# A change to a kernel

A Trainium2 kernel in raw Bass. Each change is traced through the code before it is run; then its result is given, and at the end why.

## The inputs

From the reference program:

~~~python
D_MODEL = 1024
BATCH = 1
SEQ = 256
DEPTH = 4
HEAD_DIM = 128
N_HEADS = D_MODEL // HEAD_DIM
N_DIFF_HEADS = D_MODEL // (2 * HEAD_DIM)
D_FF = 2816
ROPE_THETA = 500000.0
ROT_DIM = HEAD_DIM // 4
Q_BLOCK = 128
N_MIXERS = 3
EPS = 1e-6
NEG = -1e30
SB_NEG = -1e4
N_SB = (DEPTH + 2) // 3
N_DIFF = (DEPTH + 1) // 3
N_FOX = DEPTH // 3
kernel_name = "hybrid_sb_diff_fox_macaron"
F32 = jnp.float32
_drawn_inputs = setup_inputs
def setup_inputs(seed: int = 0) -> dict:
    key = jax.random.key(seed)
    ks = jax.random.split(key, 13)
    D, F = D_MODEL, D_FF
    x = jax.random.normal(ks[0], (BATCH, SEQ, D), F32)
    norm_g = 1.0 + 0.02 * jax.random.normal(ks[1], (DEPTH, 3, D), F32)
    final_g = 1.0 + 0.02 * jax.random.normal(ks[2], (D,), F32)
    ffn_w_gate = jax.random.normal(ks[3], (DEPTH, 2, D, F), F32) * D ** -0.5
    ffn_w_up = jax.random.normal(ks[4], (DEPTH, 2, D, F), F32) * D ** -0.5
    ffn_w_down = jax.random.normal(ks[5], (DEPTH, 2, F, D), F32) * F ** -0.5
    w_qkv = jax.random.normal(ks[6], (DEPTH, D, 3 * D), F32) * D ** -0.5
    w_o = jax.random.normal(ks[7], (DEPTH, D, D), F32) * D ** -0.5
    diff_lambda = 0.1 * jax.random.normal(ks[8], (N_DIFF, 4, HEAD_DIM), F32)
    diff_subln_g = 1.0 + 0.02 * jax.random.normal(ks[9], (N_DIFF, 2 * HEAD_DIM), F32)
    fox_w_f = jax.random.normal(ks[10], (N_FOX, D, N_HEADS), F32) * 0.5 * D ** -0.5
    fox_b_f = 2.0 + 0.1 * jax.random.normal(ks[11], (N_FOX, N_HEADS), F32)
    return {"x": x, "norm_g": norm_g, "final_g": final_g,
            "ffn_w_gate": ffn_w_gate, "ffn_w_up": ffn_w_up, "ffn_w_down": ffn_w_down,
            "w_qkv": w_qkv, "w_o": w_o,
            "diff_lambda": diff_lambda, "diff_subln_g": diff_subln_g,
            "fox_w_f": fox_w_f, "fox_b_f": fox_b_f}
def setup_inputs(seed=0):
    import zlib
    import numpy as np
    out = dict(_drawn_inputs(seed))
    spreads = {}
    factors = {'final_g': 7.805, 'diff_subln_g': 14.876, 'fox_b_f': 31.064, 'fox_w_f': 8.0}
    for name, (base, spread) in spreads.items():
        noise = np.random.default_rng([zlib.crc32(name.encode()), seed]).standard_normal(out[name].shape)
        drawn = base * np.exp(spread * noise) if base else spread * noise
        out[name] = __import__('jax').numpy.asarray(drawn.astype(out[name].dtype))
    for name, factor in factors.items():
        out[name] = (out[name] * factor).astype(out[name].dtype)
    return out
~~~

## The kernel

This version passes the check below. Parts that the changes do not touch are left out, as marked.

~~~python
import math
from contextlib import ExitStack
import numpy as np
import concourse.bass as bass
from concourse import mybir
F32 = mybir.dt.float32
F32R = mybir.dt.float32r
ALU = mybir.AluOpType
ACT = mybir.ActivationFunctionType
AX_X = mybir.AxisListType.X
P = 128
D, T, FF, DEPTH = 1024, 256, 2816, 4
HD = 128
DT = D // P
TB = T // P
COLS = 256
CHUNK = DT * COLS
HALF = CHUNK // 2
UNITS = FF // COLS
PAIRS = D // COLS
FFN_CHUNKS = 3 * UNITS
ATT_CHUNKS = 4 * PAIRS
CHUNKS = DEPTH * (2 * FFN_CHUNKS + ATT_CHUNKS)
NORMS = 3 * DEPTH + 1
V_BANK = 2, 3, 2, 0
APART = 1, 2, 0, 3
BANKS = 4
HALF_D = D // 2
FIRST_KS = DT // 2
PEELED = 4
CONSTS = 7
IDLE_TURNS = 8
RAW = 3
RING = 6
SCALE = HD ** -0.5
EPS = 1e-6
NEG = -1e30
TRI = T + P
ROWS = slice(0, P), slice(P, TRI)
STICK, DIFF, FOX = range(3)
KINDS = [i % 3 for i in range(DEPTH)]
LAM_INIT = 0.8 - 0.6 * math.exp(-0.3 * KINDS.index(DIFF))
ROT = 32
C_ONES, C_IDENT, C_LATER, C_CUM = 0, 128, 256, 384
C_STRICT_T, C_CAUSAL, C_COS, C_SIN = 640, 1024, 1408, 1664
C_END = 1920
HALVES_SWAPPED = [(i + ROT // 2) % ROT for i in range(ROT)]
ATT_ORDER = ([("v", 0), ("v", 1), ("q", 0), ("k", 0), ("v", 2), ("v", 3), ("q", 1), ("k", 1)]
             + [x for j in range(2, PAIRS) for x in (("q", j), ("k", j), ("o", j - 2))]
             + [("o", PAIRS - 2), ("o", PAIRS - 1)])
FFN_ORDER = ([("top", 0), ("bottom", 0)]
# ... lines 52 to 82 left out
def trunk(nc, stream, x_in, gains, consts, lam_in, subln_in, wf_in, bf_in, final_in, out):
    with ExitStack() as ctx:
        def sb(name, shape, dt=F32):
            return ctx.enter_context(nc.sbuf_tensor(name, shape, dt))
        def sem(name):
            return ctx.enter_context(nc.semaphore(name))
        raw = sb("raw", [P, RAW, CHUNK])
        w_hi = sb("w_hi", [P, RING, CHUNK], F32R)
        w_lo = sb("w_lo", [P, RING, CHUNK], F32R)
        x = sb("x", [P, TB, D])
        xg = sb("xg", [P, 2, DT, T], F32R)
        m_hi = sb("m_hi", [P, 4, T], F32R)
        m_lo = sb("m_lo", [P, 4, T], F32R)
        scratch = sb("scratch", [P, 4, 2 * TRI])
        wide = sb("wide", [P, DT, TRI])
        v = sb("v", [P, TB, D])
        q_t = sb("q_t", [P, 2, T])
        k_t = sb("k_t", [P, 2, T])
        w_t = sb("w_t", [P, 2, TRI])
        cst = sb("cst", [P, C_END])
        gain = sb("gain", [P, NORMS, DT])
        r_row = sb("r_row", [P, T])
        r_diag = sb("r_diag", [P, T])
        sums = sb("sums", [P, 2, TB])
        final_gain = sb("final_gain", [P, D])
        mean = sb("mean", [P, TB])
        r_col = sb("r_col", [P, TB])
# ... lines 110 to 118 left out
        lam_q = sb("lam_q", [P, 4])
# ... lines 120 to 122 left out
        subln = sb("subln", [P, 2])
# ... lines 124 to 127 left out
        bf = sb("bf", [P, 8])
        fg = sb("fg", [P, 4, TB, 8])
        cum_col = sb("cum_col", [P, TB, 8])
        acc = ctx.enter_context(nc.psum_tensor("acc", [P, 4, 512], F32))
        work = ctx.enter_context(nc.psum_tensor("work", [P, 4, 512], F32))
        raw_loaded = [sem(f"raw_loaded{i}") for i in range(RAW)]
        ident_loaded, const_loaded, gain_loaded = sem("ident_loaded"), sem("const_loaded"), sem("gain_loaded")
        x_loaded = sem("x_loaded0"), sem("x_loaded1")
        hi_ready = sem("hi_ready")
        lo_ready = sem("lo_ready")
        top_used = sem("top_used")
# ... lines 139 to 141 left out
        xg_hi_ready, xg_ready = sem("xg_hi_ready"), sem("xg_ready")
        squares_ready = sem("squares_ready")
        mean_ready, r_col_ready = sem("mean_ready"), sem("r_col_ready")
        r_diag_ready, r_row_psum, r_row_ready = sem("r_diag_ready"), sem("r_row_psum"), sem("r_row_ready")
        gu_psum = sem("gu_psum")
        silu_ready, h_ready, h_psum = sem("silu_ready"), sem("h_ready"), sem("h_psum")
        h_hi_ready, h_split = sem("h_hi_ready"), sem("h_split")
        down_used = sem("down_used")
        out_used = sem("out_used")
# ... lines 151 to 176 left out
        ident = cst[:, C_IDENT:C_IDENT + P]
# ... lines 178 to 188 left out
        s_a, s_b, s_c = (scratch[:, i, :].rearrange("p (h c) -> p h c", h=2) for i in range(3))
        head_out = scratch[:, 3, 0:2 * T]
        silu_sb = [scratch[:, 2, tb * COLS:(tb + 1) * COLS] for tb in range(TB)]
        h_sb = [[scratch[:, i, tb * COLS:(tb + 1) * COLS] for tb in range(TB)] for i in range(2)]
        lf_wide = scratch[:].rearrange("p a b -> p (a b)")[:, 0:8 * T].rearrange("p (h b n) -> p h b n", h=8, b=TB)
        both = lambda a: a.unsqueeze(1).broadcast_to([a.shape[0], 2, a.shape[1]])
        flat = lambda a: a.rearrange("p a b -> p (a b)")
        halves = lambda ap: ap.rearrange("p (h t) -> p h t", h=2)
        def proj(w, c):
            return w[:, c % RING, :].rearrange("p (k n) -> p k n", k=DT)
        def down(w, c):
            return w[:, c % RING, :].rearrange("p (k n) -> p k n", k=2)
        def x_part(bank):
            return x[:, bank % TB, bank // TB * HALF_D:(bank // TB + 1) * HALF_D]
        def turned(bank):
            return acc[:, bank, :].rearrange("p (d t) -> p d t", d=FIRST_KS)
        def turned_gained(bank):
            return wide_flat[:, bank * HALF_D:(bank + 1) * HALF_D].rearrange("p (d t) -> p d t", d=FIRST_KS)
        def xg_part(part, bank):
            return part[:, bank // TB * FIRST_KS:(bank // TB + 1) * FIRST_KS, bank % TB * P:(bank % TB + 1) * P]
        def banks_of(n):
            return (0, 2, 1, 3) if n == NORMS - 1 else (0, 1, 2, 3)
        def unit_bank(u, tb):
            return work[:, u % 2 * TB + tb, :]
        def wide_chunk(w, c):
            return w[:, c % RING, :].rearrange("p (k n) -> p k n", k=FIRST_KS)
        def ffn_steps(run, c0):
            def first(s):
                return c0 + max(0, 3 * s - 1)
            run(0, first(0), 0)
            run(1, first(1), 0)
            yield (UNITS - 3) // 2, lambda turn: (run(2, first(2), turn), run(3, first(3), turn))
            run(UNITS - 1, first(UNITS - 1), 0)
        def slot_free(eng, c, turn=0):
            if c < RING:
                return
            c -= RING
            layer, n, c0, att, no = [p for p in phases() if p[2] <= c][-1]
            what, j = (ATT_ORDER if att else FFN_ORDER)[c - c0]
            if (what, j) in (("down", UNITS - 1), ("o", PAIRS - 1)):
                eng.wait_ge(acc_ready, BANKS * (n + 1))
            elif what == "top":
                eng.wait_ge(top_used, no * UNITS + j + 1 + turn * 2)
            elif what == "bottom":
                eng.wait_ge(gu_psum, (no * UNITS + j) * TB + 2 + turn * 4)
            elif what == "down":
                eng.wait_ge(down_used, no * (UNITS - 1) + j + 1 + turn * 2)
            elif what == "v":
                eng.wait_ge(v_psum, layer * PAIRS + j // 2 * 2 + 2)
            elif what == "o":
                eng.wait_ge(out_used, layer * (PAIRS - 1) + j + 1)
            else:
                eng.wait_ge(qk_psum, 2 * (layer * PAIRS + j) + (what == "k") + 1)
        block = ctx.enter_context(nc.Block())
        @block.sync
        def _(sp):
            def load(c, chunk):
                sp.dma_start(raw[:, c % RAW, :], stream[chunk]).then_inc(raw_loaded[c % RAW], 16)
            for half in range(2):
                cols = slice(half * HALF_D, (half + 1) * HALF_D)
                sp.dma_start(x[:, :, cols], x_in[:, :, cols]).then_inc(x_loaded[half], 16)
                if half == 0:
                    sp.dma_start(gain[:], gains).then_inc(gain_loaded, 16)
            for c in range(1, RAW):
                load(c, c)
            for c in range(RAW, PEELED * RAW):
                sp.wait_ge(lo_ready, c - RAW + 1)
                load(c, c)
            for tile, source in ((cst[:, 0:C_IDENT], consts[:, 0:C_IDENT]), (cst[:, C_LATER:], consts[:, C_LATER:]), (lam_q[:], lam_in), (subln[:], subln_in),
                                 (wf[:], wf_in), (bf[:], bf_in), (final_gain[:], final_in)):
                sp.dma_start(tile, source).then_inc(const_loaded, 16)
            rounds = CHUNKS // RAW - PEELED
            with sp.Fori(0, rounds) as turn:
                for k in range(RAW):
                    sp.wait_ge(lo_ready, turn * RAW + ((PEELED - 1) * RAW + k + 1))
                    load(RAW + k, turn * RAW + (PEELED * RAW + k))
            for c in range((rounds + PEELED) * RAW, CHUNKS):
                sp.wait_ge(lo_ready, c - RAW + 1)
                load(c, c)
            for i, bank in enumerate(banks_of(NORMS - 1)):
# ... lines 269 to 295 left out
        def _(act):
            split = [0]
            own = [0]
            def own_step():
                own[0] += 1
                act.wait_ge(act_step, own[0])
            def hi(c, turn=0):
                act.wait_ge(raw_loaded[c % RAW], 16 * (c // RAW + 1) + turn * (16 * RING // RAW))
                slot_free(act, c, turn)
                nc.scalar.activation(w_hi[:, c % RING, :], raw[:, c % RAW, :], ACT.Copy).then_inc(hi_ready, 1)
            def first_hi(half):
                if half == 0:
                    act.wait_ge(raw_half_loaded, 16)
                    nc.scalar.activation(w_hi[:, 0, 0:HALF], raw[:, 0, 0:HALF], ACT.Copy).then_inc(hi_half_ready, 1)
                else:
                    act.wait_ge(raw_loaded[0], 16)
                    nc.scalar.activation(w_hi[:, 0, HALF:], raw[:, 0, HALF:], ACT.Copy).then_inc(hi_ready, 1)
                    split[0] = 1
            def split_to(c):
                while split[0] <= min(c, CHUNKS - 1):
                    hi(split[0])
                    split[0] += 1
            def ffn(layer, n, c0, _, f):
                split_to(c0 + (4 if n else 3))
                def hidden_hi(u, turn):
                    act.wait_ge(h_psum, u + 1 + turn * 2)
                    nc.scalar.activation(m_hi[:, u % 2 * 2:u % 2 * 2 + 2, :], halves(unit_bank(u, 0)),
                                         ACT.Copy).then_inc(h_hi_ready, 1)
                def step(s, c, turn):
                    u = f * UNITS + s
                    def split_next(k):
                        if 2 <= s < UNITS - 1:
                            hi(c + 3 + k, turn)
                        elif s:
                            split_to(c + 3 + k)
                    split_next(0)
                    if s:
                        hidden_hi(u - 1, turn)
                    split_next(1)
                    if s == 0:
                        act.wait_ge(r_col_ready, n + 1)
                    for tb in range(TB):
                        act.wait_ge(gu_psum, u * TB + tb + 1 + turn * 4)
                        nc.scalar.activation(silu_sb[tb], unit_bank(u, tb)[:, 0:COLS], ACT.Silu,
                                             scale=r_col[:, tb:tb + 1]).then_inc(silu_ready, 1)
                    if s == 0:
                        split_to(c0 + 4)
                    split_next(2)
                for turns, body in ffn_steps(step, c0):
                    with act.Fori(0, turns) as turn:
                        body(turn)
                    split[0] = c0 + 3 * (UNITS - 2) - 1 + RING
                hidden_hi(f * UNITS + UNITS - 1, 0)
                split_to(c0 + FFN_CHUNKS + 2)
            def attention(layer, n, c0, _, kind):
                first = layer * PAIRS
                kind = KINDS[layer]
                def values(j):
                    split_to(c0 + ATT_ORDER.index(("v", j)) + 3)
                    act.wait_ge(v_psum, first + j + 1)
                    if j == 0:
                        act.wait_ge(r_col_ready, n + 1)
                    half, tb = j // TB, j % TB
                    nc.scalar.activation(v[:, tb, half * HALF_D:(half + 1) * HALF_D], work[:, V_BANK[j], :],
                                         ACT.Identity, scale=r_col[:, tb:tb + 1]).then_inc(v_ready, 1)
                act.preload_act_table_set("natural_log_exp_and_others")
                values(0)
# ... lines 363 to 455 left out
            def gained_hi(n, bank):
                act.wait_ge(turned_ready, BANKS * n + bank + 1)
                nc.scalar.activation(xg_part(xg_hi, bank), turned_gained(bank), ACT.Copy).then_inc(xg_hi_ready, 1)
# ... lines 459 to 496 left out
        def _(dve):
# ... lines 498 to 503 left out
            def lo(c, turn=0):
                dve.wait_ge(hi_ready, c + 1 + turn * RING)
                nc.vector.tensor_tensor(w_lo[:, c % RING, :], raw[:, c % RAW, :], w_hi[:, c % RING, :].bitcast(F32),
                                        ALU.subtract).then_inc(lo_ready, 1)
# ... lines 508 to 517 left out
            def split_to(c):
                while split[0] <= min(c, CHUNKS - 1):
                    lo(split[0])
                    split[0] += 1
            def norm_mean(n):
                dve.wait_ge(squares_ready, BANKS * (n + 1))
                nc.vector.scalar_tensor_tensor(out=mean[:], in0=sums[:, 0, :], scalar=EPS, in1=sums[:, 1, :],
                                               op0=ALU.add, op1=ALU.add).then_inc(mean_ready, 1)
            def norm_diag(n):
                dve.wait_ge(r_col_ready, n + 1)
                for tb in range(TB):
                    ins = nc.vector.tensor_scalar(r_diag[:, tb * P:(tb + 1) * P], ident, r_col[:, tb:tb + 1], None,
                                                  ALU.mult)
                ins.then_inc(r_diag_ready, 1)
            def norm_row(n):
                dve.wait_ge(r_row_psum, n // 3 + 1)
                nc.vector.tensor_copy(r_row[:], acc[:, 1, 0:T]).then_inc(r_row_ready, 1)
            def ffn(layer, n, c0, _, f):
                split_to(c0 + 2)
                norm_mean(n)
                if n == 0:
                    dve.wait_ge(r_col_ready, 1)
                split_to(c0 + (4 if n else 3))
                def hidden_lo(u, turn):
                    dve.wait_ge(h_hi_ready, u + 1 + turn * 2)
                    nc.vector.tensor_tensor(m_lo[:, u % 2 * 2:u % 2 * 2 + 2, :], halves(unit_bank(u, 0)),
                                            m_hi[:, u % 2 * 2:u % 2 * 2 + 2, :].bitcast(F32),
                                            ALU.subtract).then_inc(h_split, 1)
                def step(s, c, turn):
                    u = f * UNITS + s
                    def split_next(k):
                        if 2 <= s < UNITS - 1:
                            lo(c + 3 + k, turn)
                        elif s:
                            split_to(c + 3 + k)
                    split_next(0)
                    if s:
                        hidden_lo(u - 1, turn)
                    split_next(1)
                    if s == 0:
                        dve.wait_ge(r_col_ready, n + 1)
                    for tb in range(TB):
                        dve.wait_ge(silu_ready, u * TB + tb + 1 + turn * 4)
                        nc.vector.scalar_tensor_tensor(out=h_sb[u % 2][tb], in0=unit_bank(u, tb)[:, COLS:2 * COLS],
                                                       scalar=r_col[:, tb:tb + 1], in1=silu_sb[tb], op0=ALU.mult,
                                                       op1=ALU.mult).then_inc(h_ready, 1)
                    if s == 0:
                        split_to(c0 + 4)
                    split_next(2)
                for turns, body in ffn_steps(step, c0):
                    with dve.Fori(0, turns) as turn:
                        body(turn)
                    split[0] = c0 + 3 * (UNITS - 2) - 1 + RING
                hidden_lo(f * UNITS + UNITS - 1, 0)
                split_to(c0 + FFN_CHUNKS + 1)
            def attention(layer, n, c0, _, kind):
                kind = KINDS[layer]
                first = layer * PAIRS
                if layer == 0:
                    dve.wait_ge(const_loaded, 16 * 7)
                split_to(c0 + 2)
                norm_mean(n)
                norm_diag(n)
# ... lines 581 to 583 left out
                if layer == 0:
                    lp = lam_q[:].rearrange("p (a b) -> p a b", b=2)
                    nc.vector.tensor_tensor(lam_p[:], lp[:, :, 0], lp[:, :, 1], ALU.mult).then_inc(lam_in_ready, 1)
                if layer == 0:
                    dve.wait_ge(wf_hi_ready, 1)
                    nc.vector.tensor_tensor(wf_lo[:], wf[:], wf_hi[:].bitcast(F32), ALU.subtract).then_inc(wf_ready, 1)
                if kind == DIFF:
                    nc.vector.tensor_scalar(subln_s[:], subln[:], 1.0 - LAM_INIT, None, ALU.mult)
# ... lines 592 to 594 left out
                if kind == FOX:
# ... lines 596 to 602 left out
                    nc.vector.scalar_tensor_tensor(out=flat(fg[:, 3]), in0=flat(fg[:, 0]), scalar=0.0,
                                                   in1=flat(fg[:, 2]), op0=ALU.min,
                                                   op1=ALU.subtract).then_inc(logf_ready, 1)
                dve.wait_ge(r_row_ready, n // 3 + 1)
                def forget_cums():
                    dve.wait_ge(cum_psum, 1)
                    nc.vector.tensor_copy(flat(cum_col[:]), work[:, 3, 0:2 * 8])
                    for head in range(2 * PAIRS):
                        for tb in range(TB):
                            ins = nc.vector.tensor_scalar(lf_wide[:, head, tb, :], ones, fg[:, 3, tb, head:head + 1],
                                                          None, ALU.mult)
                    ins.then_inc(lf_wide_ready, 1)
                def forget_bias():
                    for pair in range(PAIRS):
                        dve.wait_ge(bias_psum, pair + 1)
                        for h in range(2):
                            bank = work[:, 1 if pair % 2 else 3, h * T:(h + 1) * T]
# ... lines 620 to 849 left out
            def final_gained():
                dve.wait_ge(x_updated, BANKS * (NORMS - 1))
                nc.vector.tensor_tensor(last_gained, x_part(3), final_gain[:, HALF_D:], ALU.mult).then_inc(last_gained_ready, 1)
# ... lines 853 to 858 left out
        def _(pe):
# ... lines 860 to 888 left out
            def turn_part(n, bank):
                if n:
                    pe.wait_ge(x_updated, BANKS * (n - 1) + bank + 1)
                elif bank % TB == 0:
                    pe.wait_ge(x_loaded[bank // TB], 16)
                for d in range(FIRST_KS):
                    ins = nc.tensor.transpose(turned(bank)[:, d, :], x_part(bank)[:, d * P:(d + 1) * P], ident)
                ins.then_inc(turned_psum, 1)
            def norm_row(n):
                pe.wait_ge(r_diag_ready, n // 3 + 1)
                nc.tensor.matmul(acc[:, 1, 0:T], ones, r_diag[:], start=True, stop=True).then_inc(r_row_psum, 1)
            def ffn(layer, n, c0, _, f):
                def gate_up(u, tb, c, ks):
                    tokens = slice(tb * P, (tb + 1) * P)
                    for k in ks:
                        ins = product(unit_bank(u, tb), xg_hi[:, k, tokens], xg_lo[:, k, tokens],
                                      wide_chunk(w_hi, c)[:, k % FIRST_KS, :], wide_chunk(w_lo, c)[:, k % FIRST_KS, :],
                                      start=k == 0, stop=k == DT - 1)
                    return ins
# ... lines 908 to 920 left out
                def very_first_step(u):
                    pe.wait_ge(idle_ready, 1)
                    for _ in range(IDLE_TURNS):
                        nc.tensor.matmul(work[:, 3, 0:P], idle_in[:], idle_in[:], start=True, stop=True)
                    pe.wait_ge(ident_loaded, 16)
                    turn_part(0, 0)
                    turn_part(0, 1)
                    for _ in range(IDLE_TURNS // 4):
                        nc.tensor.matmul(work[:, 3, 0:P], idle_in[:], idle_in[:], start=True, stop=True)
                    pe.wait_ge(hi_half_ready, 1)
                    for tb in range(TB):
                        pe.wait_ge(xg_hi_ready, tb + 1)
                        gate_up_hi(u, tb, c0, (0, 1))
                    turn_part(0, 2)
                    turn_part(0, 3)
                    pe.wait_ge(lo_half_ready, 1)
                    for tb in range(TB):
                        pe.wait_ge(xg_ready, tb + 1)
                        gate_up_rest(u, tb, c0, (0, 1))
                    pe.wait_ge(hi_ready, 1)
                    for tb in range(TB):
                        gate_up_hi(u, tb, c0, (2, 3))
                    pe.wait_ge(lo_ready, 1)
                    gate_up_rest(u, 0, c0, (2, 3))
                    gate_up_rest(u, 1, c0, (2, 3)).then_inc(top_used, 1)
                    pe.wait_ge(hi_ready, 2)
                    for tb in range(TB):
                        pe.wait_ge(xg_hi_ready, 3 + tb)
                        gate_up_hi(u, tb, c0 + 1, bottom)
                    pe.wait_ge(lo_ready, 2)
                    for tb in range(TB):
                        pe.wait_ge(xg_ready, 3 + tb)
                        gate_up_rest(u, tb, c0 + 1, bottom).then_inc(gu_psum, 1)
                def first_step(u):
                    turn_part(n, 2)
                    pe.wait_ge(lo_ready, c0 + 1)
                    pe.wait_ge(xg_ready, BANKS * n + 1)
                    gate_up(u, 0, c0, top)
                    turn_part(n, 3)
                    pe.wait_ge(xg_ready, BANKS * n + 2)
                    gate_up(u, 1, c0, top).then_inc(top_used, 1)
                def step(s, c, turn):
                    u = f * UNITS + s
                    if s == 0 and n == 0:
                        very_first_step(u)
                        return
                    if s == 0:
                        first_step(u)
                    else:
                        pe.wait_ge(lo_ready, c + 1 + turn * RING)
                        gate_up(u, 0, c, top)
                        gate_up(u, 1, c, top).then_inc(top_used, 1)
                        hidden(u - 1, turn)
                    pe.wait_ge(lo_ready, c + 2 + turn * RING)
                    for tb in range(TB):
                        if s == 0:
                            pe.wait_ge(xg_ready, BANKS * n + 3 + tb)
                        gate_up(u, tb, c + 1, bottom).then_inc(gu_psum, 1)
                    if s == UNITS - 1:
                        unit_down(s - 1, c + 2, turn, (0, 1))
                        hidden(u, turn)
                        unit_down(s - 1, c + 2, turn, (2, 3)).then_inc(down_used, 1)
                    elif s:
                        unit_down(s - 1, c + 2, turn).then_inc(down_used, 1)
                def hidden(u, turn):
                    pe.wait_ge(h_ready, u * TB + 2 + turn * 4)
                    for t in range(2):
                        for tb in range(TB):
                            ins = nc.tensor.transpose(unit_bank(u, 0)[:, t * T + tb * P:t * T + (tb + 1) * P],
                                                      h_sb[u % 2][tb][:, t * P:(t + 1) * P], ident)
                    ins.then_inc(h_psum, 1)
                def unit_down(s, c, turn, banks=(0, 1, 2, 3)):
                    u = f * UNITS + s
                    if banks[0] == 0:
                        pe.wait_ge(lo_ready, c + 1 + turn * RING)
                        pe.wait_ge(h_split, u + 1 + turn * 2)
                    return contract_pair(c, u % 2 * 2, s == 0, banks)
                def last_down():
                    u, c = f * UNITS + UNITS - 1, c0 + FFN_CHUNKS - 1
                    pe.wait_ge(lo_ready, c + 1)
                    pe.wait_ge(h_split, u + 1)
                    contract_last(c, u % 2 * 2, n + 1)
                for turns, body in ffn_steps(step, c0):
# ... lines 1004 to 1006 left out
            def attention(layer, n, c0, _, kind):
                kind = KINDS[layer]
                first = layer * PAIRS
                if layer == 0:
                    pe.wait_ge(const_loaded, 16 * 7)
                def values(js):
                    half = js[0] // 2
                    for part in range(2):
                        c = c0 + ATT_ORDER.index(("v", 2 * half + part))
                        pe.wait_ge(lo_ready, c + 1)
                        for j in js:
                            tokens = slice(j % TB * P, (j % TB + 1) * P)
                            if half == 0:
                                pe.wait_ge(xg_ready, BANKS * n + TB * part + j + 1)
                            for k in range(part * FIRST_KS, (part + 1) * FIRST_KS):
                                ins = product(work[:, V_BANK[j], :], xg_hi[:, k, tokens], xg_lo[:, k, tokens],
                                              wide_chunk(w_hi, c)[:, k % FIRST_KS, :],
                                              wide_chunk(w_lo, c)[:, k % FIRST_KS, :], start=k == 0, stop=k == DT - 1)
                            if part:
                                ins.then_inc(v_psum, 1)
                            elif j == 0:
                                turn_part(n, 3)
# ... lines 1029 to 1044 left out
                def forget_cums():
                    pe.wait_ge(logf_ready, 1)
                    nc.tensor.matmul(work[:, 3, 0:8], cum[:, 0:P], fg[:, 3, 0, :], start=True, stop=True)
                    nc.tensor.matmul(work[:, 3, 8:16], ones, fg[:, 3, 0, :], start=True, stop=False)
                    nc.tensor.matmul(work[:, 3, 8:16], cum[:, 0:P], fg[:, 3, 1, :], start=False,
                                     stop=True).then_inc(cum_psum, 1)
# ... lines 1051 to 1212 left out
def kernel(x, norm_g, final_g, ffn_w_gate, ffn_w_up, ffn_w_down, w_qkv, w_o,
# ... lines 1214 to 1219 left out
    columns = lambda w, u: w[:, u * COLS:(u + 1) * COLS].reshape(DT, P, COLS).transpose(1, 0, 2).reshape(P, CHUNK)
    rows = lambda w, u: w[u * 2 * P:(u + 1) * 2 * P].reshape(2, P, D).transpose(1, 0, 2).reshape(P, CHUNK)
# ... lines 1222 to 1224 left out
    both = lambda a, b, i, u: wide_rows(np.concatenate([w[half(i), u * COLS:(u + 1) * COLS] for w in (a, b)], 1))
    chunks = []
    for layer in range(DEPTH):
        for part in range(3):
# ... lines 1229 to 1232 left out
                           else columns(cut[what], j) for what, j in ATT_ORDER]
            else:
                g, u_, d = (w[layer, part // 2] for w in (gate, up, down_w))
                chunks += [rows(d, u) if what == "down" else both(g, u_, int(what == "bottom"), u)
                           for what, u in FFN_ORDER]
    for c, chunk in enumerate(chunks):
        stream[c] = chunk
# ... lines 1240 to 1253 left out
    args = [nc.dram_tensor(f"{name}_dram", arr.shape, F32, kind="ExternalInput").ap() for name, arr in arrays.items()]
    out = nc.dram_tensor("out_dram", (P, TB, D), F32, kind="ExternalOutput").ap()
# ... lines 1256 to 1259 left out
~~~

## The check

Each version is built for the chip and then run in the instruction-level simulator with its race detector on. The run must end, and the outputs must be finite and agree with the reference within bounds. A version can fail by a data race, a semaphore race, a deadlock, NaN or inf, wrong values, a read of memory that it has not written, or a refusal by the build. The simulator fills memory that was never written with NaN and refuses most reads of bytes that still belong to an earlier tile.

## Change 1, to the kernel above

~~~diff
--- before.py
+++ after.py
@@ -17,6 +17,9 @@
 CHUNK = DT * COLS
 HALF = CHUNK // 2
 UNITS = FF // COLS
+TURNED = 2
+OWN_UNITS = UNITS - TURNED
+LOOPED = 4
 PAIRS = D // COLS
 FFN_CHUNKS = 3 * UNITS
 ATT_CHUNKS = 4 * PAIRS
@@ -28,7 +31,7 @@
 HALF_D = D // 2
 FIRST_KS = DT // 2
 PEELED = 4
-CONSTS = 7
+CONSTS = 6
 IDLE_TURNS = 8
 RAW = 3
 RING = 6
@@ -95,14 +98,9 @@
         m_lo = sb("m_lo", [P, 4, T], F32R)
         scratch = sb("scratch", [P, 4, 2 * TRI])
         wide = sb("wide", [P, DT, TRI])
-        v = sb("v", [P, TB, D])
-        q_t = sb("q_t", [P, 2, T])
-        k_t = sb("k_t", [P, 2, T])
-        w_t = sb("w_t", [P, 2, TRI])
         cst = sb("cst", [P, C_END])
         gain = sb("gain", [P, NORMS, DT])
         r_row = sb("r_row", [P, T])
-        r_diag = sb("r_diag", [P, T])
         sums = sb("sums", [P, 2, TB])
         final_gain = sb("final_gain", [P, D])
         mean = sb("mean", [P, TB])
@@ -128,9 +126,17 @@
         bf = sb("bf", [P, 8])
         fg = sb("fg", [P, 4, TB, 8])
         cum_col = sb("cum_col", [P, TB, 8])
+        with ExitStack() as attention_ctx:
+            v = attention_ctx.enter_context(nc.sbuf_tensor("v", [P, TB, D], F32))
+            q_t = attention_ctx.enter_context(nc.sbuf_tensor("q_t", [P, 2, T], F32))
+            k_t = attention_ctx.enter_context(nc.sbuf_tensor("k_t", [P, 2, T], F32))
+            w_t = attention_ctx.enter_context(nc.sbuf_tensor("w_t", [P, 2, TRI], F32))
+            r_diag = attention_ctx.enter_context(nc.sbuf_tensor("r_diag", [P, T], F32))
+        xn = sb("xn", [P, 2, DT, T], F32R)
         acc = ctx.enter_context(nc.psum_tensor("acc", [P, 4, 512], F32))
         work = ctx.enter_context(nc.psum_tensor("work", [P, 4, 512], F32))
         raw_loaded = [sem(f"raw_loaded{i}") for i in range(RAW)]
+        ones_loaded = sem("ones_loaded")
         ident_loaded, const_loaded, gain_loaded = sem("ident_loaded"), sem("const_loaded"), sem("gain_loaded")
         x_loaded = sem("x_loaded0"), sem("x_loaded1")
         hi_ready = sem("hi_ready")
@@ -144,6 +150,9 @@
         mean_ready, r_col_ready = sem("mean_ready"), sem("r_col_ready")
         r_diag_ready, r_row_psum, r_row_ready = sem("r_diag_ready"), sem("r_row_psum"), sem("r_row_ready")
         gu_psum = sem("gu_psum")
+        normed_ready, xn_hi_ready, xn_ready = sem("normed_ready"), sem("xn_hi_ready"), sem("xn_ready")
+        gate_rest_ready, gate_ready, own_silu_ready = sem("gate_rest_ready"), sem("gate_ready"), sem("own_silu_ready")
+        up_rest_ready, up_ready, own_h_ready = sem("up_rest_ready"), sem("up_ready"), sem("own_h_ready")
         silu_ready, h_ready, h_psum = sem("silu_ready"), sem("h_ready"), sem("h_psum")
         h_hi_ready, h_split = sem("h_hi_ready"), sem("h_split")
         down_used = sem("down_used")
@@ -189,6 +198,8 @@
         s_a, s_b, s_c = (scratch[:, i, :].rearrange("p (h c) -> p h c", h=2) for i in range(3))
         head_out = scratch[:, 3, 0:2 * T]
         silu_sb = [scratch[:, 2, tb * COLS:(tb + 1) * COLS] for tb in range(TB)]
+        xn_hi, xn_lo = xn[:, 0], xn[:, 1]
+        gate_rest, up_rest, gate_sb, up_sb = (scratch[:, i, 0:2 * T].rearrange("p (h t) -> p h t", h=2) for i in range(4))
         h_sb = [[scratch[:, i, tb * COLS:(tb + 1) * COLS] for tb in range(TB)] for i in range(2)]
         lf_wide = scratch[:].rearrange("p a b -> p (a b)")[:, 0:8 * T].rearrange("p (h b n) -> p h b n", h=8, b=TB)
         both = lambda a: a.unsqueeze(1).broadcast_to([a.shape[0], 2, a.shape[1]])
@@ -208,8 +219,10 @@
             return part[:, bank // TB * FIRST_KS:(bank // TB + 1) * FIRST_KS, bank % TB * P:(bank % TB + 1) * P]
         def banks_of(n):
             return (0, 2, 1, 3) if n == NORMS - 1 else (0, 1, 2, 3)
-        def unit_bank(u, tb):
-            return work[:, u % 2 * TB + tb, :]
+        def unit_bank(s, tb):
+            return work[:, s * TB + tb, :]
+        def own_bank(pair):
+            return work[:, 2 * pair:2 * pair + 2, :]
         def wide_chunk(w, c):
             return w[:, c % RING, :].rearrange("p (k n) -> p k n", k=FIRST_KS)
         def ffn_steps(run, c0):
@@ -217,7 +230,9 @@
                 return c0 + max(0, 3 * s - 1)
             run(0, first(0), 0)
             run(1, first(1), 0)
-            yield (UNITS - 3) // 2, lambda turn: (run(2, first(2), turn), run(3, first(3), turn))
+            run(2, first(2), 0)
+            run(3, first(3), 0)
+            yield (UNITS - 5) // 2, lambda turn: (run(4, first(4), turn), run(5, first(5), turn))
             run(UNITS - 1, first(UNITS - 1), 0)
         def slot_free(eng, c, turn=0):
             if c < RING:
@@ -251,10 +266,11 @@
                     sp.dma_start(gain[:], gains).then_inc(gain_loaded, 16)
             for c in range(1, RAW):
                 load(c, c)
+            sp.dma_start(cst[:, 0:C_IDENT], consts[:, 0:C_IDENT]).then_inc(ones_loaded, 16)
             for c in range(RAW, PEELED * RAW):
                 sp.wait_ge(lo_ready, c - RAW + 1)
                 load(c, c)
-            for tile, source in ((cst[:, 0:C_IDENT], consts[:, 0:C_IDENT]), (cst[:, C_LATER:], consts[:, C_LATER:]), (lam_q[:], lam_in), (subln[:], subln_in),
+            for tile, source in ((cst[:, C_LATER:], consts[:, C_LATER:]), (lam_q[:], lam_in), (subln[:], subln_in),
                                  (wf[:], wf_in), (bf[:], bf_in), (final_gain[:], final_in)):
                 sp.dma_start(tile, source).then_inc(const_loaded, 16)
             rounds = CHUNKS // RAW - PEELED
@@ -317,35 +333,54 @@
                     split[0] += 1
             def ffn(layer, n, c0, _, f):
                 split_to(c0 + (4 if n else 3))
-                def hidden_hi(u, turn):
-                    act.wait_ge(h_psum, u + 1 + turn * 2)
-                    nc.scalar.activation(m_hi[:, u % 2 * 2:u % 2 * 2 + 2, :], halves(unit_bank(u, 0)),
+                def turned_hidden_hi(s):
+                    u = f * UNITS + s
+                    act.wait_ge(h_psum, f * TURNED + s + 1)
+                    nc.scalar.activation(m_hi[:, u % 2 * 2:u % 2 * 2 + 2, :], halves(unit_bank(s, 0)),
                                          ACT.Copy).then_inc(h_hi_ready, 1)
+                def normed_hi(bank):
+                    act.wait_ge(normed_ready, BANKS * f + bank + 1)
+                    nc.scalar.activation(xg_part(xn_hi, bank), turned_gained(bank), ACT.Copy).then_inc(xn_hi_ready, 1)
                 def step(s, c, turn):
                     u = f * UNITS + s
+                    own_u = f * OWN_UNITS + s - TURNED
                     def split_next(k):
-                        if 2 <= s < UNITS - 1:
+                        if LOOPED <= s < UNITS - 1:
                             hi(c + 3 + k, turn)
                         elif s:
                             split_to(c + 3 + k)
                     split_next(0)
-                    if s:
-                        hidden_hi(u - 1, turn)
+                    if s in (1, 2):
+                        turned_hidden_hi(s - 1)
+                    if s < TURNED:
+                        split_next(1)
+                        if s == 1:
+                            for bank in range(BANKS):
+                                normed_hi(bank)
+                        if s == 0:
+                            act.wait_ge(r_col_ready, n + 1)
+                        for tb in range(TB):
+                            act.wait_ge(gu_psum, u * TB + tb + 1)
+                            nc.scalar.activation(silu_sb[tb], unit_bank(s, tb)[:, 0:COLS], ACT.Silu,
+                                                 scale=r_col[:, tb:tb + 1]).then_inc(silu_ready, 1)
+                        if s == 0:
+                            split_to(c0 + 4)
+                        split_next(2)
+                        return
+                    act.wait_ge(top_used, u + 1 + turn * 2)
+                    nc.scalar.activation(gate_rest, own_bank(0)[:, :, T:2 * T], ACT.Copy).then_inc(gate_rest_ready, 1)
                     split_next(1)
-                    if s == 0:
-                        act.wait_ge(r_col_ready, n + 1)
-                    for tb in range(TB):
-                        act.wait_ge(gu_psum, u * TB + tb + 1 + turn * 4)
-                        nc.scalar.activation(silu_sb[tb], unit_bank(u, tb)[:, 0:COLS], ACT.Silu,
-                                             scale=r_col[:, tb:tb + 1]).then_inc(silu_ready, 1)
-                    if s == 0:
-                        split_to(c0 + 4)
+                    act.wait_ge(gate_ready, own_u + 1 + turn * 2)
+                    nc.scalar.activation(gate_sb, gate_sb, ACT.Silu).then_inc(own_silu_ready, 1)
+                    act.wait_ge(gu_psum, u * TB + 2 + turn * 4)
+                    nc.scalar.activation(up_rest, own_bank(1)[:, :, T:2 * T], ACT.Copy).then_inc(up_rest_ready, 1)
                     split_next(2)
+                    act.wait_ge(own_h_ready, own_u + 1 + turn * 2)
+                    nc.scalar.activation(m_hi[:, u % 2 * 2:u % 2 * 2 + 2, :], up_sb, ACT.Copy).then_inc(h_hi_ready, 1)
                 for turns, body in ffn_steps(step, c0):
                     with act.Fori(0, turns) as turn:
                         body(turn)
                     split[0] = c0 + 3 * (UNITS - 2) - 1 + RING
-                hidden_hi(f * UNITS + UNITS - 1, 0)
                 split_to(c0 + FFN_CHUNKS + 2)
             def attention(layer, n, c0, _, kind):
                 first = layer * PAIRS
@@ -530,7 +565,7 @@
                                                   ALU.mult)
                 ins.then_inc(r_diag_ready, 1)
             def norm_row(n):
-                dve.wait_ge(r_row_psum, n // 3 + 1)
+                dve.wait_ge(r_row_psum, n + 1)
                 nc.vector.tensor_copy(r_row[:], acc[:, 1, 0:T]).then_inc(r_row_ready, 1)
             def ffn(layer, n, c0, _, f):
                 split_to(c0 + 2)
@@ -538,43 +573,77 @@
                 if n == 0:
                     dve.wait_ge(r_col_ready, 1)
                 split_to(c0 + (4 if n else 3))
-                def hidden_lo(u, turn):
-                    dve.wait_ge(h_hi_ready, u + 1 + turn * 2)
-                    nc.vector.tensor_tensor(m_lo[:, u % 2 * 2:u % 2 * 2 + 2, :], halves(unit_bank(u, 0)),
+                def turned_hidden_lo(s):
+                    u = f * UNITS + s
+                    dve.wait_ge(h_hi_ready, u + 1)
+                    nc.vector.tensor_tensor(m_lo[:, u % 2 * 2:u % 2 * 2 + 2, :], halves(unit_bank(s, 0)),
                                             m_hi[:, u % 2 * 2:u % 2 * 2 + 2, :].bitcast(F32),
                                             ALU.subtract).then_inc(h_split, 1)
+                def normed(bank):
+                    row = r_row[:, bank % TB * P:(bank % TB + 1) * P]
+                    nc.vector.tensor_tensor(turned_gained(bank), turned_gained(bank),
+                                            row.unsqueeze(1).broadcast_to([P, FIRST_KS, P]),
+                                            ALU.mult).then_inc(normed_ready, 1)
+                def normed_lo(bank):
+                    dve.wait_ge(xn_hi_ready, BANKS * f + bank + 1)
+                    nc.vector.tensor_tensor(xg_part(xn_lo, bank), turned_gained(bank), xg_part(xn_hi, bank).bitcast(F32),
+                                            ALU.subtract).then_inc(xn_ready, 1)
                 def step(s, c, turn):
                     u = f * UNITS + s
+                    own_u = f * OWN_UNITS + s - TURNED
                     def split_next(k):
-                        if 2 <= s < UNITS - 1:
+                        if LOOPED <= s < UNITS - 1:
                             lo(c + 3 + k, turn)
                         elif s:
                             split_to(c + 3 + k)
                     split_next(0)
-                    if s:
-                        hidden_lo(u - 1, turn)
+                    if s in (1, 2):
+                        turned_hidden_lo(s - 1)
+                    if s < TURNED:
+                        if s == 1:
+                            norm_row(n)
+                            dve.wait_ge(r_row_ready, n + 1)
+                            for bank in range(BANKS):
+                                normed(bank)
+                        split_next(1)
+                        if s == 1:
+                            for bank in range(BANKS):
+                                normed_lo(bank)
+                        if s == 0:
+                            dve.wait_ge(r_col_ready, n + 1)
+                        for tb in range(TB):
+                            dve.wait_ge(silu_ready, (f * TURNED + s) * TB + tb + 1)
+                            nc.vector.scalar_tensor_tensor(out=h_sb[s][tb], in0=unit_bank(s, tb)[:, COLS:2 * COLS],
+                                                           scalar=r_col[:, tb:tb + 1], in1=silu_sb[tb], op0=ALU.mult,
+                                                           op1=ALU.mult).then_inc(h_ready, 1)
+                        if s == 0:
+                            norm_diag(n)
+                            split_to(c0 + 4)
+                        split_next(2)
+                        return
+                    dve.wait_ge(gate_rest_ready, own_u + 1 + turn * 2)
+                    nc.vector.tensor_tensor(gate_sb, own_bank(0)[:, :, 0:T], gate_rest, ALU.add).then_inc(gate_ready, 1)
                     split_next(1)
-                    if s == 0:
-                        dve.wait_ge(r_col_ready, n + 1)
-                    for tb in range(TB):
-                        dve.wait_ge(silu_ready, u * TB + tb + 1 + turn * 4)
-                        nc.vector.scalar_tensor_tensor(out=h_sb[u % 2][tb], in0=unit_bank(u, tb)[:, COLS:2 * COLS],
-                                                       scalar=r_col[:, tb:tb + 1], in1=silu_sb[tb], op0=ALU.mult,
-                                                       op1=ALU.mult).then_inc(h_ready, 1)
-                    if s == 0:
-                        split_to(c0 + 4)
+                    dve.wait_ge(up_rest_ready, own_u + 1 + turn * 2)
+                    nc.vector.tensor_tensor(up_sb, own_bank(1)[:, :, 0:T], up_rest, ALU.add).then_inc(up_ready, 1)
+                    dve.wait_ge(own_silu_ready, own_u + 1 + turn * 2)
+                    dve.wait_ge(up_ready, own_u + 1 + turn * 2)
+                    nc.vector.tensor_tensor(up_sb, up_sb, gate_sb, ALU.mult).then_inc(own_h_ready, 1)
                     split_next(2)
+                    dve.wait_ge(h_hi_ready, u + 1 + turn * 2)
+                    nc.vector.tensor_tensor(m_lo[:, u % 2 * 2:u % 2 * 2 + 2, :], up_sb,
+                                            m_hi[:, u % 2 * 2:u % 2 * 2 + 2, :].bitcast(F32),
+                                            ALU.subtract).then_inc(h_split, 1)
                 for turns, body in ffn_steps(step, c0):
                     with dve.Fori(0, turns) as turn:
                         body(turn)
                     split[0] = c0 + 3 * (UNITS - 2) - 1 + RING
-                hidden_lo(f * UNITS + UNITS - 1, 0)
                 split_to(c0 + FFN_CHUNKS + 1)
             def attention(layer, n, c0, _, kind):
                 kind = KINDS[layer]
                 first = layer * PAIRS
                 if layer == 0:
-                    dve.wait_ge(const_loaded, 16 * 7)
+                    dve.wait_ge(const_loaded, 16 * 6)
                 split_to(c0 + 2)
                 norm_mean(n)
                 norm_diag(n)
@@ -603,7 +672,7 @@
                     nc.vector.scalar_tensor_tensor(out=flat(fg[:, 3]), in0=flat(fg[:, 0]), scalar=0.0,
                                                    in1=flat(fg[:, 2]), op0=ALU.min,
                                                    op1=ALU.subtract).then_inc(logf_ready, 1)
-                dve.wait_ge(r_row_ready, n // 3 + 1)
+                dve.wait_ge(r_row_ready, n + 1)
                 def forget_cums():
                     dve.wait_ge(cum_psum, 1)
                     nc.vector.tensor_copy(flat(cum_col[:]), work[:, 3, 0:2 * 8])
@@ -895,7 +964,7 @@
                     ins = nc.tensor.transpose(turned(bank)[:, d, :], x_part(bank)[:, d * P:(d + 1) * P], ident)
                 ins.then_inc(turned_psum, 1)
             def norm_row(n):
-                pe.wait_ge(r_diag_ready, n // 3 + 1)
+                pe.wait_ge(r_diag_ready, n + 1)
                 nc.tensor.matmul(acc[:, 1, 0:T], ones, r_diag[:], start=True, stop=True).then_inc(r_row_psum, 1)
             def ffn(layer, n, c0, _, f):
                 def gate_up(u, tb, c, ks):
@@ -959,35 +1028,74 @@
                     turn_part(n, 3)
                     pe.wait_ge(xg_ready, BANKS * n + 2)
                     gate_up(u, 1, c0, top).then_inc(top_used, 1)
+                def own_gate_up(pair, c):
+                    for t in range(2):
+                        bank, cols = work[:, 2 * pair + t, :], slice(t * P, (t + 1) * P)
+                        for k in range(DT):
+                            hi, lo = proj(w_hi, c)[:, k, cols], proj(w_lo, c)[:, k, cols]
+                            if k:
+                                nc.tensor.matmul(bank[:, 0:T], lo, xn_hi[:, k, :], start=False, stop=False,
+                                                 skip_group_check=True)
+                            ins = nc.tensor.matmul(halves(bank), hi, xn[:, :, k, :], start=k == 0, stop=k == DT - 1,
+                                                   skip_group_check=True)
+                            if k == 0:
+                                nc.tensor.matmul(bank[:, 0:T], lo, xn_hi[:, k, :], start=False, stop=False,
+                                                 skip_group_check=True)
+                            if t == 0 and k == DT // 2 - 1:
+                                yield
+                        if pair:
+                            ins.then_inc(gu_psum, 1)
+                    if not pair:
+                        ins.then_inc(top_used, 1)
                 def step(s, c, turn):
                     u = f * UNITS + s
+                    own_u = f * OWN_UNITS + s - TURNED
                     if s == 0 and n == 0:
-                        very_first_step(u)
+                        very_first_step(s)
                         return
                     if s == 0:
-                        first_step(u)
+                        first_step(s)
+                    elif s < TURNED:
+                        pe.wait_ge(lo_ready, c + 1)
+                        gate_up(s, 0, c, top)
+                        gate_up(s, 1, c, top).then_inc(top_used, 1)
+                        hidden(s - 1)
+                    if s < TURNED:
+                        pe.wait_ge(lo_ready, c + 2)
+                        for tb in range(TB):
+                            if s == 0:
+                                pe.wait_ge(xg_ready, BANKS * n + 3 + tb)
+                            gate_up(s, tb, c + 1, bottom).then_inc(gu_psum, 1)
+                            if s and tb == 0:
+                                if n == 0:
+                                    pe.wait_ge(ones_loaded, 16)
+                                norm_row(n)
+                        if s:
+                            pe.wait_ge(r_row_ready, n + 1)
+                            unit_down(s - 1, c + 2, turn).then_inc(down_used, 1)
+                        return
+                    pe.wait_ge(lo_ready, c + 1 + turn * RING)
+                    if s == TURNED:
+                        pe.wait_ge(xn_ready, BANKS * (f + 1))
                     else:
-                        pe.wait_ge(lo_ready, c + 1 + turn * RING)
-                        gate_up(u, 0, c, top)
-                        gate_up(u, 1, c, top).then_inc(top_used, 1)
-                        hidden(u - 1, turn)
+                        pe.wait_ge(gate_ready, own_u + turn * 2)
+                    for _ in own_gate_up(0, c):
+                        if s == TURNED:
+                            hidden(s - 1)
                     pe.wait_ge(lo_ready, c + 2 + turn * RING)
-                    for tb in range(TB):
-                        if s == 0:
-                            pe.wait_ge(xg_ready, BANKS * n + 3 + tb)
-                        gate_up(u, tb, c + 1, bottom).then_inc(gu_psum, 1)
-                    if s == UNITS - 1:
-                        unit_down(s - 1, c + 2, turn, (0, 1))
-                        hidden(u, turn)
-                        unit_down(s - 1, c + 2, turn, (2, 3)).then_inc(down_used, 1)
-                    elif s:
-                        unit_down(s - 1, c + 2, turn).then_inc(down_used, 1)
-                def hidden(u, turn):
-                    pe.wait_ge(h_ready, u * TB + 2 + turn * 4)
+                    if s == TURNED:
+                        pe.wait_ge(h_split, u)
+                    else:
+                        pe.wait_ge(up_ready, own_u + turn * 2)
+                    for _ in own_gate_up(1, c + 1):
+                        pass
+                    unit_down(s - 1, c + 2, turn).then_inc(down_used, 1)
+                def hidden(s):
+                    pe.wait_ge(h_ready, (f * TURNED + s) * TB + 2)
                     for t in range(2):
                         for tb in range(TB):
-                            ins = nc.tensor.transpose(unit_bank(u, 0)[:, t * T + tb * P:t * T + (tb + 1) * P],
-                                                      h_sb[u % 2][tb][:, t * P:(t + 1) * P], ident)
+                            ins = nc.tensor.transpose(unit_bank(s, 0)[:, t * T + tb * P:t * T + (tb + 1) * P],
+                                                      h_sb[s][tb][:, t * P:(t + 1) * P], ident)
                     ins.then_inc(h_psum, 1)
                 def unit_down(s, c, turn, banks=(0, 1, 2, 3)):
                     u = f * UNITS + s
@@ -1008,7 +1116,7 @@
                 kind = KINDS[layer]
                 first = layer * PAIRS
                 if layer == 0:
-                    pe.wait_ge(const_loaded, 16 * 7)
+                    pe.wait_ge(const_loaded, 16 * 6)
                 def values(js):
                     half = js[0] // 2
                     for part in range(2):
@@ -1233,7 +1341,8 @@
                            else columns(cut[what], j) for what, j in ATT_ORDER]
             else:
                 g, u_, d = (w[layer, part // 2] for w in (gate, up, down_w))
-                chunks += [rows(d, u) if what == "down" else both(g, u_, int(what == "bottom"), u)
+                chunks += [rows(d, u) if what == "down" else both(g, u_, int(what == "bottom"), u) if u < TURNED
+                           else columns(u_ if what == "bottom" else g, u)
                            for what, u in FFN_ORDER]
     for c, chunk in enumerate(chunks):
         stream[c] = chunk
~~~

### Trace

1. Hunks in diff order.
 - Constants: `TURNED` 2, `OWN_UNITS` 9, `LOOPED` 4, `CONSTS` 6.
 - SBUF: `v`, `q_t`, `k_t`, `w_t`, `r_diag` go into an inner stack that closes before `xn` is allocated.
 - Nine semaphores for the new unit path, plus `ones_loaded`.
 - Views on `scratch` 0..3. `unit_bank(s, tb)` is now work bank 2s+tb, and `own_bank(pair)` is banks 2·pair and 2·pair+1.
 - `ffn_steps` peels four steps and loops (11−5)//2 = 3 turns.
 - SP loads the ones columns early; `const_loaded` now counts six DMAs.
 - ACT, DVE and PE: units 0 and 1 stay turned; units 2..10 form gate and up with features on partitions, from `xn`.
 - `norm_diag` and `norm_row` also run in each FFN, counted by n+1.
 - Host: chunks of units ≥ 2 become `columns`.

2. Space and overlay. `v` 8192, `q_t` 2048, `k_t` 2048, `w_t` 3072, `r_diag` 1024: 16384 bytes. `xn` is 2·8·256·4 = 16384. If the freed range is reused, `xn_hi` covers `v`, `xn_lo` covers the rest, and `r_diag` lies under `xn_lo` k=7. Growth is zero.

3. Does `normed_lo` destroy `r_diag` before PE reads it? PE's `norm_row` matmul reads `r_diag` and increments `r_row_psum`. DVE's `norm_row` waits `r_row_psum` ≥ n+1 before `normed_lo` in program order. Closed.

4. Overlay across phases. Attention writes `v` on ACT after `v_psum`, which PE raises after all the FFN's matmuls; the Trainium skill's tensor engine page says matmuls complete in program order. Attention's `norm_diag` waits `r_col_ready`, which follows the norm of an x updated from the last down product, itself behind `h_split` of unit 10 and so behind every `xn` read. In the other direction, `normed_hi` follows that FFN's norm, hence attention's output. The attention bodies are left out; the printed chains order the transitions.

5. Counters of the row. Attention formerly had n=1,4,7,10 and used n//3+1. Now n=0..11 each produce one, so n+1 matches on `r_diag_ready`, `r_row_psum` and `r_row_ready`. Printed waits were all changed.

6. Constants. Remaining tuples: later constants, `lam_q`, `subln`, `wf`, `bf`, `final_gain`: six. PE waits `ones_loaded` 16 at n=0 before the ones matmul. `ident` for DVE's `norm_diag` follows `silu_ready`, `gu_psum` and PE's `ident_loaded` wait.

7. acc bank 1 in the FFN. By step 1, PE has waited `xg_ready` 4(n+1) in step 0 (the first step waits the same), so `turned(1)` is consumed. The matmul writes the bank, DVE copies it, and `pe.wait_ge(r_row_ready, n + 1)` precedes `unit_down(0)`. No collision.

8. Step 1 deadlock test, c=c0+2. DVE splits c0+5, splits hidden 0, then waits for the row. PE needs chunk c0+3 (DVE split through c0+4 in step 0) and `r_diag_ready` (DVE step 0). ACT splits c0+6 before `normed_hi`, and DVE splits c0+6 after `normed`. PE's second `gate_up` raises `gu_psum` before waiting for `r_row_ready`. No cycle.

9. Is `turned_gained` overwritten while ACT still reads it for `xg_hi`? PE waits all four `xg_ready` before the row matmul. `gained_lo` is left out, but its printed analogue subtracts `xn_hi`, and PE's own reads of `xg_hi` need it finished. The in-place multiply uses identical patterns.

10. Step 2, c=c0+5. PE waits `xn_ready` 4(f+1), writes banks 0,1. Bank 0 held hidden 0, whose `h_split` was awaited by `unit_down(0)`; bank 1's readers precede `h_ready`. At the yield `hidden(1)` transposes into bank 2, another bank than the open group. Pair 1 then waits `h_split` ≥ f·11+2, both turned units split. ACT and DVE reach the turned hidden 1 before their own work. Scratch 0 and 1 (`h_sb`) are read by hidden 0 and hidden 1 before `top_used` and `gu_psum` allow overwriting.

11. Accumulation. k=0 hi starts over all 512 columns, then lo adds into 0:256; the last k=7 instruction is hi with stop. Columns 0:256 hold hi·xn_hi + lo·xn_hi, 256:512 hold hi·xn_lo; ACT copies the second half and DVE adds. One PSUM operand in each DVE instruction is legal. Output is 512 fp32, one bank. `proj` reads [8, 256], which is what `columns` writes. Result [t, tokens] with features on partitions matches `m_hi`. Whether `skip_group_check` is used in the left-out `product` is unseen.

12. Counts, middle unit s=5, turn 1 (unit 7). `top_used` f·11+5+1+2 = f·11+8; `gate_ready` waited by PE f·9+3+2 = f·9+5, the units 2..6. `gu_psum` (f·11+5)·2+2+4 = (f·11+8)·2, two per unit since the increment sits in the t loop. Silu and h counts use f·2+s; two turned units per FFN. All agree.

13. Hazards in own units. `gate_rest`: ACT rewrites after `gate_ready`. `up_rest`: after `own_h_ready`. `up_sb`: DVE rewrites after `h_hi_ready`. `gate_sb`: in-place Silu waits `gate_ready`; the multiply waits `own_silu_ready` and `up_ready`. m slot u%2: `gu_psum` of unit s follows `unit_down(s-2)` on PE. ACT and DVE reads of one bank pair are ordered by the rest semaphores.

14. Ring and last step. Step 3 splits through c0+13; the loop starts at 11+3 = 14; its last turn ends at 31, and `split[0]` = 27−1+6 = 32. Step 10, c=29, splits 32..34. Chunk 34 needs down 8, done in PE step 9. ACT's chunk c+5 splits come before its `own_h_ready` wait and DVE's come after raising it, so neither blocks the other. `last_down` waits `h_split` f·11+11, delivered by step 10 itself, so removal of the trailing hidden calls loses nothing.

15. Weighing. No fault follows from the printed lines. Riskiest is `xn_lo` over `r_diag`, closed by `dve.wait_ge(r_row_psum, n + 1)`. Unseen attention and builder lines carry the residue. The forecast is a pass.

Verdict before the run: it passes the check (chance of passing: 82 in 100).

### Result

The version passed the check. It also gave the right result on a Trainium2 chip.

## Why change 1 passed

A near version read memory that it had not written, or went out of bounds:

~~~text
RuntimeError: Attempt to read data for sbuf tensor cst (id: 15) accessed memory that's uninitialized
~~~

From that version to this one (the hunks that bear on the fault; 7 others are left out):

~~~diff
--- before.py
+++ after.py
@@ -136,4 +137,5 @@
         work = ctx.enter_context(nc.psum_tensor("work", [P, 4, 512], F32))
         raw_loaded = [sem(f"raw_loaded{i}") for i in range(RAW)]
+        ones_loaded = sem("ones_loaded")
         ident_loaded, const_loaded, gain_loaded = sem("ident_loaded"), sem("const_loaded"), sem("gain_loaded")
         x_loaded = sem("x_loaded0"), sem("x_loaded1")
@@ -263,8 +267,9 @@
             for c in range(1, RAW):
                 load(c, c)
+            sp.dma_start(cst[:, 0:C_IDENT], consts[:, 0:C_IDENT]).then_inc(ones_loaded, 16)
             for c in range(RAW, PEELED * RAW):
                 sp.wait_ge(lo_ready, c - RAW + 1)
                 load(c, c)
-            for tile, source in ((cst[:, 0:C_IDENT], consts[:, 0:C_IDENT]), (cst[:, C_LATER:], consts[:, C_LATER:]), (lam_q[:], lam_in), (subln[:], subln_in),
+            for tile, source in ((cst[:, C_LATER:], consts[:, C_LATER:]), (lam_q[:], lam_in), (subln[:], subln_in),
                                  (wf[:], wf_in), (bf[:], bf_in), (final_gain[:], final_in)):
                 sp.dma_start(tile, source).then_inc(const_loaded, 16)
@@ -1063,4 +1068,6 @@
                             gate_up(s, tb, c + 1, bottom).then_inc(gu_psum, 1)
                             if s and tb == 0:
+                                if n == 0:
+                                    pe.wait_ge(ones_loaded, 16)
                                 norm_row(n)
                         if s:
~~~

The easiest place to break is FFN 0. `norm_row` now runs there, and `nc.tensor.matmul(acc[:, 1, 0:T], ones, r_diag[:], ...)` reads the ones columns of `cst`. Before the change, `ones` was first needed in attention, behind `pe.wait_ge(const_loaded, 16 * 7)`. Now SP issues `cst[:, 0:C_IDENT]` right after chunks 1 and 2, with no wait in front, and PE executes `pe.wait_ge(ones_loaded, 16)` when n is 0.

The near version left that DMA behind the load of chunk 11, which waits `lo_ready` 9. Before DVE's `norm_row`, DVE has split only through chunk 5 (`lo_ready` 6). DVE then waits `r_row_psum`, so the columns cannot arrive before the matmul on any schedule. The message names `cst` but not the reader; the ones matmul is the likely one. The rule, bytes written and awaited before the first read, comes from the message and the code.

Change 1 also avoids a second fault, which no run shown here tests; the hunks that bear on it are not among those printed above. With `run(2, ...)` left inside the four-turn loop of the kernel before the change, `s == TURNED` and `s in (1, 2)` would repeat the turned hidden work of unit 1 on every turn. Peeling steps 2 and 3 prevents it; the test `LOOPED <= s` only moves the peeled steps to `split_to`.

The trace in hindsight. The forecast was right. Step 6 decided it with the `ones_loaded` wait, though it did not trace why the early DMA position matters, and step 15 ranked `xn_lo` over `r_diag` as riskier. Step 12's counts hold: unit 7 gives `top_used` f·11+8. Step 14's hold too: the loop starts at chunk 14, and chunk 34 reuses the slot of 28, down 8. Step 4 rested on the left-out attention bodies, step 9 on `gained_lo`, step 11 on `product`, and step 14 on the partly hidden `FFN_ORDER`. The pass settles these doubts for the simulator, and the separate chip result shows right values there.

To carry over. When a computation is moved into an earlier phase, find the load of every constant it reads, check that a wait there covers it, and check that the load's own waits do not depend on that computation.
